# A change to a kernel

A Trainium2 kernel in Tile. Each change is traced through the code before it is run; then its result is given, and at the end why.

## The inputs

From the reference program:

~~~python
D_MODEL = 1024
BATCH = 1
SEQ = 512
DEPTH = 1
CHUNK = 64
N_MEM = 256
EPS = 1e-6
NEG_INF = -1e30
N_NORMS = 6
BRANCH_DIM = D_MODEL // 2
N_BRANCH = 3
HEAD_DIM = 64
A_Q_HEADS = BRANCH_DIM // HEAD_DIM
A_KV_HEADS = 2
A_GROUP = A_Q_HEADS // A_KV_HEADS
A_Q_DIM = A_Q_HEADS * HEAD_DIM
A_KV_DIM = A_KV_HEADS * HEAD_DIM
WINDOW = 128
WINDOW_CHUNKS = WINDOW // CHUNK
ATT_BLOCK = 128
SGU_CHUNK = 128
SGU_GROUPS = 4
SGU_DIM = BRANCH_DIM
SGU_GROUP_DIM = SGU_DIM // SGU_GROUPS
POOL_WINDOWS = (2, 4, 8, 16)
POOL_GROUPS = 4
POOL_DIM = BRANCH_DIM
POOL_GROUP_DIM = POOL_DIM // POOL_GROUPS
IN_SIZES = (A_Q_DIM, A_KV_DIM, A_KV_DIM, SGU_DIM, SGU_DIM, POOL_DIM, N_BRANCH * D_MODEL)
IN_DIM = A_Q_DIM + 2 * A_KV_DIM + 2 * SGU_DIM + POOL_DIM + N_BRANCH * D_MODEL
MEM_HEADS = 4
MEM_HEAD_DIM = 128
MEM_DIM = MEM_HEADS * MEM_HEAD_DIM
D_FF = 4 * D_MODEL
MLA_HEADS = 8
MLA_Q_RANK = 384
MLA_KV_RANK = 256
MLA_NOPE_DIM = 64
MLA_ROPE_DIM = 32
MLA_V_DIM = 64
FOX_HEADS = 8
def setup_inputs(seed=0):
    out = dict(first_inputs(seed))
    for name, value in second_inputs(seed + 1).items():
        if name != "x":
            out[name + "_2"] = value
    return out
def setup_inputs(seed=0):
    import zlib
    import numpy as np
    out = dict(_drawn_inputs(seed))
    spreads = {}
    factors = {'attn_sinks': 8.0,
     'b_ada_2': 8.0,
     'norm1_g_2': 8.0,
     'mla_qa_g_2': 8.0,
     'mla_kva_g_2': 8.0,
     'w_uq_2': 4.902,
     'mla_q_g_2': 8.0,
     'mla_k_g_2': 8.0,
     'fox_q_g_2': 8.0,
     'fox_k_g_2': 8.0,
     'b_f_2': 4.184,
     'norm2_g_2': 8.0}
    for name, (base, spread) in spreads.items():
        noise = np.random.default_rng([zlib.crc32(name.encode()), seed]).standard_normal(out[name].shape)
        drawn = base * np.exp(spread * noise) if base else spread * noise
        out[name] = __import__('jax').numpy.asarray(drawn.astype(out[name].dtype))
    for name, factor in factors.items():
        out[name] = (out[name] * factor).astype(out[name].dtype)
    return out
~~~

## The kernel

This version passes the check below. Parts that the changes do not touch are left out, as marked.

~~~python
import math
from contextlib import ExitStack
import numpy as np
import concourse.bass as bass
import concourse.tile as tile
from concourse import mybir
from concourse._compat import with_exitstack
import concourse._compat as _compat
def _warn_once_fixed(msg, *args, **kwargs):
    kwargs.pop("level", None)
    pass
_compat.warn_once_per_call_stack = _warn_once_fixed
_compat.log.warn_once_per_call_stack = _warn_once_fixed
try:
    import concourse.bass as _b
    _b.log.warn_once_per_call_stack = _warn_once_fixed
except Exception:
    pass
FT = mybir.dt.float32
FR = mybir.dt.float32r
BF = mybir.dt.bfloat16
F16 = mybir.dt.float16
I32 = mybir.dt.int32
U32 = mybir.dt.uint32
AF = mybir.ActivationFunctionType
OP = mybir.AluOpType
AX = mybir.AxisListType
PSUM = bass.MemoryType.PSUM
DRAM = bass.MemoryType.DRAM
S = 512
D = 1024
KT = 8
EPS = 1e-6
NEG = -1e30
P_LAYOUT = [
# ... lines 36 to 44 left out
P_N = _n
C_LAYOUT = [
# ... lines 47 to 54 left out
C_N = _n
# ... lines 56 to 58 left out
    def put(name, a):
        a = np.asarray(a, f)
        c[:, C_COL[name]:C_COL[name] + a.shape[1]] = a
# ... lines 62 to 82 left out
def pack_fm(w, tiles):
    k = w.shape[0] // 128
    cols = np.concatenate(tiles)
    a = w[:, cols].reshape(k, 128, len(tiles), 128)
    return np.ascontiguousarray(a.transpose(2, 1, 0, 3))
def rng_tiles(lo, hi):
    return [np.arange(i, i + 128) for i in range(lo, hi, 128)]
def col(v):
    return np.asarray(v).reshape(-1, 128).T
# ... lines 92 to 146 left out
    def put(name, b):
        b = np.asarray(b)
        b = b.reshape(128, -1)
        p[:, P_COL[name]:P_COL[name] + b.shape[1]] = b
# ... lines 151 to 179 left out
def tile_kernel(ctx, tc, I, out):
    nc = tc.nc
    V, A, G, T = nc.vector, nc.scalar, nc.gpsimd, nc.tensor
    per = ctx.enter_context(tc.tile_pool(name="per", bufs=1))
    dram = ctx.enter_context(tc.tile_pool(name="dram", bufs=1, space=DRAM))
    class Pools:
        pass
    pl = Pools()
    def open_psum(**bufs):
        st = ExitStack()
        pl.psum = st.enter_context(tc.tile_pool(name="psum", bufs=1, space=PSUM, reuse_waits="tile"))
        pl.banks = bufs
        return st
    def ps(name, tag, shape=(128, 512)):
        return pl.psum.tile(list(shape), FT, name=name, tag=tag, bufs=pl.banks[tag])
    x = per.tile([128, KT, S], FT, name="x")
    prm = per.tile([128, P_N], FT, name="prm")
    cst = per.tile([128, C_N], FT, name="cst")
    nc.sync.dma_start(x[:, 0], I["xT"][:, 0])
    nc.sync.dma_start(prm, I["params"])
    def P(name, j=0, n=1):
        return prm[:, P_COL[name] + j:P_COL[name] + j + n]
    def C(name, j=0, n=1):
        return cst[:, C_COL[name] + j:C_COL[name] + j + n]
    ident = C("ident", 0, 128)
    one = C("one")
    def g(name, dt=FT, shape=(128, 512)):
        return pl.g.tile(list(shape), dt, name=name, tag="g")
    def small(name, n, dt=FT):
        if n <= 8:
            return pl.sm.tile([128, n], dt, name=name, tag="s", bufs=40)
        return pl.sm.tile([128, n], dt, name=name, tag="sb", bufs=6)
    def split(h, l, src, scale=None, eng=None):
        if scale is None:
            A.activation(h, src, AF.Copy)
            (eng or V).tensor_tensor(l, src, h.bitcast(FT), op=OP.subtract)
        else:
            A.activation(h, src, AF.Copy, scale=scale)
            V.scalar_tensor_tensor(l, src, scale, h.bitcast(FT), op0=OP.mult, op1=OP.subtract)
    fillers = []
    count = [0]
    def fetch(ap, n=1024, eng=None):
        r = pl.w.tile([128, 1024], FT, name="wr", tag="wr", bufs=pl.nr)
        nc.sync.dma_start(r[:, :n], ap)
        h = pl.w.tile([128, 1024], FR, name="wh", tag="wh", bufs=pl.nh)
        l = pl.w.tile([128, 1024], FR, name="wl", tag="wl", bufs=pl.nh)
        split(h[:, :n], l[:, :n], r[:, :n], eng=eng)
        count[0] += 1
        if fillers and count[0] % 3 == 0:
            fillers.pop(0)()
        return h[:, :n], l[:, :n]
    def mm3(o, pairs):
        n = len(pairs)
        for j, ((wh, wl), (xh, xl)) in enumerate(pairs):
            T.matmul(o, wh, xh, start=j == 0, stop=False)
            T.matmul(o, wh, xl, start=False, stop=False)
            T.matmul(o, wl, xh, start=False, stop=j == n - 1)
    def linear(w, X, tag="mm"):
        h, l = w if isinstance(w, tuple) else fetch(w, len(X) * 128)
        h = h.rearrange("p (k c) -> p k c", c=128)
        l = l.rearrange("p (k c) -> p k c", c=128)
        o = ps("acc", tag)
        mm3(o, [((h[:, j], l[:, j]), X[j]) for j in range(len(X))])
        return o
    def linear2(w, X):
        k = len(X)
        h, l = w if isinstance(w, tuple) else fetch(w, 2 * k * 128)
        h = h.rearrange("p (m k c) -> p m k c", m=2, k=k)
        l = l.rearrange("p (m k c) -> p m k c", m=2, k=k)
        for a in range(2):
            o = ps("acc", "mm")
            mm3(o, [((h[:, a, j], l[:, a, j]), X[j]) for j in range(k)])
            yield o
    def ss_cols(o, sq, rhs):
        for t in range(sq.shape[-1] // 128):
            T.matmul(o[:, t], sq[:, t * 128:(t + 1) * 128], rhs, start=True, stop=True)
    def rsqrt_mean(dst, src, n, inv):
        v = small("vv", n)
        V.tensor_scalar(v, src, inv, EPS, op0=OP.mult, op1=OP.add)
        G.tensor_tensor(dst, v, mhalf[:, :n], op=OP.pow)
    def bcast(r, name, tag="tp", nt=4):
        o = ps(name, tag)
        for t in range(nt):
            T.transpose(o[:, t * 128:(t + 1) * 128], r[:, t:t + 1].to_broadcast([128, 128]), ident)
        return o
    def token_rstd(sq, dim, nt=4, name="rs"):
        o = ps(name + "_p", "tp")
        ov = o[:, :nt].rearrange("p (t c) -> p t c", c=1)
        ss_cols(ov, sq, one)
        r = small(name, nt)
        rsqrt_mean(r, o[:, :nt], nt, 1.0 / dim)
        return r
    class SumSq:
        def __init__(self, width=512, tag="sq"):
            self.acc, self.width, self.tag = None, width, tag
        def add(self, src):
            if self.width == 256:
                q = pl.bd.tile([128, 256], FT, name="sq", tag=self.tag, bufs=3)
            else:
                q = g("sq")
            A.activation(q, src, AF.Square)
            if self.acc is None:
                self.acc = q
            else:
                G.tensor_tensor(self.acc, self.acc, q, op=OP.add)
    st1 = ExitStack()
    pl.sm = st1.enter_context(tc.tile_pool(name="small", bufs=1))
    pl.w = st1.enter_context(tc.tile_pool(name="weights", bufs=1))
    pl.nr, pl.nh = 3, 4
    stg1 = ExitStack()
    pl.bd = stg1.enter_context(tc.tile_pool(name="boundary", bufs=1))
    pl.g = stg1.enter_context(tc.tile_pool(name="generic", bufs=32))
    sta = ExitStack()
    adp = sta.enter_context(tc.tile_pool(name="ada", bufs=1))
    st_ps = open_psum(mm=4, sc=2, tp=2)
    ada = {}
    def ada_unit(c, k):
        def run():
            r = pl.w.tile([128, 1024], FT, name="wr", tag="wr", bufs=pl.nr)
            nc.sync.dma_start(r, I["w_ada"][k * 128:(k + 1) * 128, c * 1024:(c + 1) * 1024])
            if k == 0:
                ada[c] = adp.tile([128, 1024], FT, name="adaacc", tag="adaacc", bufs=1)
# ... lines 302 to 310 left out
    ALL = slice(0, 512)
    HALVES = (slice(0, 256), slice(256, 512))
    class Gained:
        def __init__(self, j0):
            self.j0, self.X, self.R, self.ss = j0, [], None, {}
        def take(self, k, c=ALL):
            if len(self.X) == k:
                self.X.append((g("xh", FR), g("xl", FR)))
            h, l = self.X[k]
            split(h[:, c], l[:, c], x[:, k, c], P("g_norm", self.j0 + k))
            if k == 0:
                self.ss[c.start] = SumSq(c.stop - c.start, "sq2")
            self.ss[c.start].add(x[:, k, c])
        def finish(self, c=ALL):
            n = (c.stop - c.start) // 128
            r = token_rstd(self.ss[c.start].acc, D, nt=n, name="nr")
            rp = bcast(r, "nrb", nt=n)
            if self.R is None:
                self.R = g("R")
            V.tensor_copy(self.R[:, c], rp[:, :n * 128])
            return self.R
    class Collect:
        def __init__(self, j0, c=ALL):
            self.j0, self.c, self.n = j0, c, c.stop - c.start
            self.ys, self.ss = [], SumSq(self.n)
        def take(self, o, keep):
            if keep is not o:
                A.activation(keep, o, AF.Copy)
            self.ss.add(o)
            self.ys.append(keep)
        def finish(self, then):
            r = token_rstd(self.ss.acc, D, nt=self.n // 128, name="pr")
            rp = bcast(r, "prb", nt=self.n // 128)[:, :self.n]
            for k in range(KT):
                t = g("pt_")[:, :self.n]
                V.scalar_tensor_tensor(t, self.ys[k], P("g_norm", self.j0 + k), rp, op0=OP.mult, op1=OP.mult)
                (G if k in (2, 5) else V).tensor_tensor(x[:, k, self.c], x[:, k, self.c], t, op=OP.add)
                then(k, self.c)
    def part(X, c):
        return [(h[:, c], l[:, c]) for h, l in X]
    def linears_halved(ws_, X):
        os_ = [ps("acc", "mm") for _ in ws_]
        for c in HALVES:
            for (h, l), o in zip(ws_, os_):
                h_ = h.rearrange("p (k c) -> p k c", c=128)
                l_ = l.rearrange("p (k c) -> p k c", c=128)
                mm3(o[:, c], [((h_[:, j], l_[:, j]), p) for j, p in enumerate(part(X, c))])
        return os_
# ... lines 359 to 368 left out
    X = n0.X
    identb = per.tile([128, 128], BF, name="identb")
    V.tensor_copy(identb, ident)
    maskw = per.tile([128, 256], BF, name="maskw")
# ... lines 373 to 375 left out
    maskc = per.tile([128, 128], BF, name="maskc")
    io = per.tile([128, 128], FT, name="io")
    G.iota(io, pattern=[[1, 128]], base=0, channel_multiplier=-1, allow_small_or_imprecise_dtypes=True)
    V.tensor_scalar(maskc, io, 0.0, NEG, op0=OP.is_gt, op1=OP.mult)
    mhalf = per.tile([128, 64], FT, name="mhalf")
    G.memset(mhalf, -0.5)
    mod = per.tile([128, 48], FT, name="mod")
    silc = per.tile([128, 8], FT, name="silc")
    first_p = [linear(w, X) for w in w_first]
    R = n0.finish()
# ... lines 386 to 391 left out
    br = st2.enter_context(tc.tile_pool(name="branches", bufs=1))
    def proj_in(m):
        return linear(I["w_in"][m], X)
    def branch_tiles():
        h = br.tile([128, 4, 512], FR, name="bh", tag="bh", bufs=2)
        l = br.tile([128, 4, 512], FR, name="bl", tag="bl", bufs=2)
        return h, l
# ... lines 399 to 403 left out
    nc.sync.dma_start(bs, bass.AP(tensor=I["b_s"].tensor, offset=I["b_s"].offset, ap=[[0, 128], [128, 4], [1, 128]]))
    gs = g("gs")
    nc.sync.dma_start(gs, bass.AP(tensor=I["g_sgu"].tensor, offset=I["g_sgu"].offset, ap=[[0, 128], [1, 512]]))
    def gelu_in(o):
        z = g("suz")
        V.tensor_tensor(z, o, R, op=OP.mult)
        A.activation(z, z, AF.Gelu_apprx_tanh)
        return z
# ... lines 412 to 420 left out
        A.activation(z, o, AF.Square, accum_out=ss)
        r = small("rsv", 1)
        rsqrt_mean(r, ss, 1, 1.0 / 512)
        V.scalar_tensor_tensor(z, o, r, gs, op0=OP.mult, op1=OP.mult)
# ... lines 425 to 433 left out
        V.tensor_tensor(z, z, u[c], op=OP.mult)
# ... lines 435 to 438 left out
    for gi, w in enumerate((2, 4, 8, 16)):
        o = proj_in(14 + gi)
        c = br.tile([128, 528], FT, name="pc", tag="pc", bufs=2)
# ... lines 442 to 445 left out
        while step < w:
            lo += step
            b = br.tile([128, 528], FT, name="pb", tag="pb", bufs=2)
# ... lines 449 to 456 left out
        o = ps("po", "sc")
# ... lines 458 to 463 left out
        V.tensor_tensor(d, o, R, op=OP.mult)
# ... lines 465 to 468 left out
    V.tensor_tensor(vf, o, R, op=OP.mult)
# ... lines 470 to 474 left out
    NG = 8
# ... lines 476 to 478 left out
    def gate(j):
        if j >= len(order):
            return
        n, m = order[j]
        o = proj_in(18 + n * 8 + m)
        t = br.tile([128, 512], FT, name="gate", tag="gate", bufs=NG)
        V.tensor_tensor(t, o, R, op=OP.mult)
        A.activation(t, t, AF.Sigmoid)
        gate_of[n, m] = t
# ... lines 488 to 565 left out
    M = []
# ... lines 567 to 575 left out
    mp_ = st2.enter_context(tc.tile_pool(name="mem", bufs=1, reuse_waits="tile"))
    mem = mp_.tile([128, KT, 256], FT, name="mem")
    nc.sync.dma_start(mem, I["memT"])
    MX = []
    mh = mp_.tile([128, KT, 256], FR, name="mh_")
    ml = mp_.tile([128, KT, 256], FR, name="ml_")
# ... lines 582 to 588 left out
    Rm = mp_.tile([128, 256], FT, name="Rm")
    V.tensor_copy(Rm, rm_p[:, :256])
    mk = mp_.tile([128, 4, 256], FT, name="mk")
    mv = mp_.tile([128, 2, 512], FT, name="mv")
    n2 = Gained(16)
    y1.finish(n2.take)
    X = n2.X
# ... lines 596 to 599 left out
        o = ps("acc", "mm")
        mm3(o[:, :256], [((h[:, j], l[:, j]), MX[j]) for j in range(KT)])
        V.tensor_tensor(mk[:, m], o[:, :256], Rm, op=OP.mult)
    ov = [ps("acc", "mm"), ps("acc", "mm")]
# ... lines 604 to 616 left out
    R = n2.finish()
    sc_m = 1.0 / math.sqrt(128)
    OM = []
    qms, pms = {}, {}
    def mem_query(hd):
        o = linear(I["w_q_mem"][hd], X)
        qms[hd] = g("qm")
        V.tensor_tensor(qms[hd], o, R, op=OP.mult)
    def mem_scores(hd):
        p = pms[hd] = mp_.tile([128, 4, 256], FT, name="pm", tag="pm", bufs=2)
        for tp in range(2):
# ... lines 628 to 642 left out
    def mem_values(hd):
        p = pms[hd]
        pts = []
        for kb in range(2):
            pp = ps("ptm", "tp")
            for t in range(4):
                T.transpose(pp[:, t * 128:(t + 1) * 128], p[:, t, kb * 128:(kb + 1) * 128], ident)
# ... lines 650 to 652 left out
            else:
                A.activation(pt, pp, AF.Copy)
            pts.append(pt)
        o = ps("om", "tp")
        for kb in range(2):
            T.matmul(o, mv[:, kb, hd * 128:(hd + 1) * 128], pts[kb], start=kb == 0, stop=kb == 1)
        h, l = g("omh", FR), g("oml", FR)
        split(h, l, o)
        OM.append((h, l))
    mem_query(0)
    mem_query(1)
# ... lines 664 to 669 left out
    mem_values(3)
    ys = [g("y") for _ in range(KT)]
    n4 = Gained(32)
    for c in HALVES:
        y3 = Collect(24, c)
        m = 0
        for mp in range(4):
# ... lines 677 to 679 left out
            for a in range(2):
                o = ps("acc", "mm")
                mm3(o[:, c], [((h[:, a, j], l[:, a, j]), p) for j, p in enumerate(part(OM, c))])
                y3.take(o[:, c], ys[m][:, c])
                m += 1
# ... lines 685 to 687 left out
        R = n4.finish(c)
    X = n4.X
    first_p = linears_halved(w_next, X)
    st2.close()
    st3 = ExitStack()
    tab = st3.enter_context(tc.tile_pool(name="tables", bufs=1, reuse_waits="tile", side="right"))
    st2 = ExitStack()
    ff = st2.enter_context(tc.tile_pool(name="ffn", bufs=1, reuse_waits="tile"))
    yacc = ff.tile([128, KT, 512], FT, name="yacc")
    MAGIC = 12582912.0
# ... lines 698 to 700 left out
        V.tensor_scalar(ang, posf, invf, None, op0=OP.mult)
        kq = g("kq")
        V.tensor_scalar(kq, ang, 1.0 / (2.0 * math.pi), MAGIC, op0=OP.mult, op1=OP.add)
        V.tensor_scalar(kq, kq, MAGIC, None, op0=OP.subtract)
# ... lines 705 to 712 left out
        A.activation(cs, ang, AF.Sin, scale=0.5)
# ... lines 714 to 716 left out
    def table(sn, cs, a, b, sgn, more, name):
        bc = small("bc", 1)
        V.tensor_tensor(bc, b, sgn, op=OP.mult)
        ac = a
        if more is not None:
            ac = small("ac", 1)
            V.tensor_tensor(ac, a, more, op=OP.mult)
        t = tab.tile([128, 512], FT, name=name, tag=name)
        V.tensor_scalar(t, cs, ac, None, op0=OP.mult)
        V.scalar_tensor_tensor(t, sn, bc, t, op0=OP.mult, op1=OP.add)
        tabs[name] = t
    def rotary_tables():
        posi = g("posi", I32)
        nc.sync.dma_start(posi, bass.AP(tensor=I["pos"].tensor, offset=I["pos"].offset, ap=[[0, 128], [1, 512]]))
        posf = g("posf")
        V.tensor_copy(posf, posi)
        sn, cs = trig(posf, C("invf_e"))
        table(sn, cs, P("qa_e"), P("qb_e"), C("sgn_e"), P("ka_e"), "tq_e")
        sn, cs = trig(posf, C("invf_o"))
        table(sn, cs, P("qa_o"), P("qb_o"), C("sgn_o"), P("ka_o"), "tq_o")
        table(sn, cs, P("kpa"), P("kpb"), C("sgn_o"), None, "tk")
    for gr in range(4):
        U = []
        for m in range(8):
            j = gr * 8 + m
            o = first_p[j] if j < len(first_p) else linear(I["w_up"][j], X)
            z = g("uz")
            V.scalar_tensor_tensor(z, o, 0.0, R, op0=OP.max, op1=OP.mult)
            G.tensor_tensor(z, z, z, op=OP.mult)
            h = ff.tile([128, 512], FR, name="uh", tag="uh", bufs=10)
            l = ff.tile([128, 512], FR, name="ul", tag="ul", bufs=10)
            split(h, l, z)
            U.append((h, l))
        if gr == 3:
            break
        for m in range(KT):
            o = linear(I["w_down"][gr * 8 + m], U)
            if gr == 0:
                A.activation(yacc[:, m], o, AF.Copy)
            else:
                V.tensor_tensor(yacc[:, m], o, yacc[:, m], op=OP.add)
        if gr == 1:
            rotary_tables()
        if gr == 2:
            while fillers:
                fillers.pop(0)()
    class Modulated:
        def __init__(self, gname, sh, scl):
            self.g1 = small("g1", 8)
            self.sh = sh
            V.scalar_tensor_tensor(self.g1, mod[:, scl * 8:scl * 8 + 8], 1.0, P(gname, 0, 8), op0=OP.add, op1=OP.mult)
            self.X, self.ss = [], {}
        def take(self, k, c=ALL):
            if k == 0:
                self.ss[c.start] = SumSq(c.stop - c.start, "sq2")
            self.ss[c.start].add(x[:, k, c])
        def finish(self, c=ALL):
            n = c.stop - c.start
            r = token_rstd(self.ss[c.start].acc, D, nt=n // 128, name="mr")
            rp = bcast(r, "mrb", nt=n // 128)[:, :n]
            for k in range(KT):
                if len(self.X) == k:
                    self.X.append(pl.X())
                t = pl.bd.tile([128, 256], FT, name="mt", tag="mt", bufs=3)
                V.tensor_tensor(t, x[:, k, c], rp, op=OP.mult)
                A.activation(t, t, AF.Identity, scale=self.g1[:, k:k + 1],
                             bias=mod[:, self.sh * 8 + k:self.sh * 8 + k + 1])
                h, l = self.X[k]
                split(h[:, c], l[:, c], t)
    pl.X = lambda: (g("xh", FR), g("xl", FR))
    m1 = Modulated("norm1", 0, 1)
    for c in HALVES:
        y5 = Collect(40, c)
        for m in range(KT):
            h, l = fetch(I["w_down"][24 + m])
            h = h.rearrange("p (k c) -> p k c", c=128)
            l = l.rearrange("p (k c) -> p k c", c=128)
            o = ps("acc", "mm")
            mm3(o[:, c], [((h[:, j], l[:, j]), p) for j, p in enumerate(part(U, c))])
            V.tensor_tensor(yacc[:, m, c], o[:, c], yacc[:, m, c], op=OP.add)
            y5.take(yacc[:, m, c], yacc[:, m, c])
        if c.start:
            w_next = [fetch(I["w_in2"][m]) for m in (3, 4, 0, 1)]
        y5.finish(m1.take)
        m1.finish(c)
    X = m1.X
    first_p = linears_halved(w_next, X)
    st2.close()
    sta.close()
    st2 = ExitStack()
    at = st2.enter_context(tc.tile_pool(name="attn", bufs=1, reuse_waits="tile"))
    def low_rank(ws_, gname, dim, name):
        parts, acc = [], SumSq()
        for j, w in enumerate(ws_):
            o = linear(w, X) if len(w.shape) == 3 else w
            h, l = g(name + "h", FR), g(name + "l", FR)
            split(h, l, o, P(gname, j))
            acc.add(o)
            parts.append((h, l))
        r = at.tile([128, 4], FT, name=name + "r", tag=name + "r")
        o = ps("lr_p", "tp")
        ss_cols(o[:, :4].rearrange("p (t c) -> p t c", c=1), acc.acc, one)
        rsqrt_mean(r, o[:, :4], 4, 1.0 / dim)
        return parts, r
# ... lines 821 to 826 left out
    A.activation(sq, o, AF.Square)
    sskpe_p = ps("sskpe", "tp")
    ss_cols(sskpe_p[:, :4].rearrange("p (t c) -> p t c", c=1), sq, C("kpe"))
    sskpe = small("sskpe", 4)
    V.tensor_copy(sskpe, sskpe_p[:, :4])
    kp = g("kp")
    V.tensor_tensor(kp, misc, tabs["tk"], op=OP.mult)
    kr_p = ps("kr_p", "tp")
    T.matmul(kr_p, C("krep", 0, 128)[0:64], kp[0:64], start=True, stop=True)
    krot = at.tile([128, 512], FT, name="krot")
    A.activation(krot, kr_p, AF.Copy)
    rckv_p = bcast(rckv, "rckvb")
    Rckv = g("Rckv")
# ... lines 840 to 843 left out
    kn = []
    sk_p = ps("sk_p", "tp")
    for m in range(4):
        o = ps("acc", "mm")
        mm3(o, [((h[:, m, k], l[:, m, k]), CKV[k]) for k in range(2)])
        zz = at.tile([128, 512], FT, name="kn", tag="kn", bufs=4)
        V.tensor_tensor(zz, o, Rckv, op=OP.mult)
        s = g("kns")
        A.activation(s, zz, AF.Square)
        ss_cols(sk_p[:, m * 8:m * 8 + 8].rearrange("p (t c) -> p t c", c=2), s, C("half", 0, 2))
        kn.append(zz)
    ks = small("ks", 32)
    V.tensor_tensor(ks.rearrange("p (m t c) -> p m t c", m=4, t=4),
                    sk_p[:, :32].rearrange("p (m t c) -> p m t c", m=4, t=4),
                    sskpe[:, None, :, None].to_broadcast([128, 4, 4, 2]), op=OP.add)
    rk = at.tile([128, 32], FT, name="rk", tag="rk")
# ... lines 860 to 863 left out
    vmla = at.tile([128, 4, 512], FT, name="vmla")
    for t in range(4):
        tk = slice(t * 128, (t + 1) * 128)
        o = ps("acc", "mm")
        mm3(o, [((CKV[k][0][:, tk], CKV[k][1][:, tk]), (h[:, k], l[:, k])) for k in range(2)])
        A.activation(vmla[:, t], o, AF.Copy, scale=rckv[:, t:t + 1])
    fq, fk = [], []
    rf = at.tile([128, 64], FT, name="rf", tag="rf")
# ... lines 872 to 881 left out
    vfox = at.tile([128, 4, 512], FT, name="vfox")
# ... lines 883 to 890 left out
    selb = at.tile([24, 8], BF, name="selb")
    fc = at.tile([24, 512], BF, name="fc", tag="fc")
    nfc = at.tile([24, 512], BF, name="nfc", tag="nfc")
# ... lines 894 to 905 left out
        A.activation(e, e, AF.Exp, scale=-1.0)
        V.tensor_scalar(d, e, 2.0, None, op0=OP.add)
        V.reciprocal(d, d)
        V.tensor_tensor(e, e, d, op=OP.mult)
        V.tensor_tensor(d, e, e, op=OP.mult)
# ... lines 911 to 913 left out
        V.scalar_tensor_tensor(pz, pz, 1.0, e, op0=OP.add, op1=OP.mult)
        V.tensor_scalar(z, z, 0.0, None, op0=OP.min)
# ... lines 916 to 931 left out
    SEG = [0, 128, 384, 768]
    PSEG = [0, 512, 896, 1152]
    ATT = {}
    def scores(i, score, rq):
        bankC, bankA, bankB = ps("sC", "sc"), ps("sA", "sc"), ps("sB", "sc")
        s = [bankA[:, 0:128], bankB[:, 0:256], bankA[:, 128:512], bankC[:, 0:512]]
        p = at.tile([128, 1280], FT, name="ap", tag="ap", bufs=3)
# ... lines 939 to 957 left out
    def values(j, vt_, o):
        pts = []
        for a in range(2):
            p = ATT.pop(2 * j + a)
            pt = at.tile([128, 1280], FT, name="apt", tag="apt", bufs=2)
# ... lines 963 to 982 left out
    st_ps = open_psum(mm=3, sc=3, tp=2)
    Q, wuq, fgain = {}, {}, small("fg", 1)
    V.scalar_tensor_tensor(fgain, P("fox_q"), 0.125, P("fox_k"), op0=OP.mult, op1=OP.mult)
    def fox_norm(zt, c0, gain, name):
        o = ps("fb_p", "tp")
        rx = g("rx")
        A.activation(rx.rearrange("p (t c) -> p t c", c=64), rf[:, c0:c0 + 8, None].to_broadcast([128, 8, 64]), AF.Copy)
        for t in range(4):
            T.transpose(o[:, t * 128:(t + 1) * 128], rx[:, t * 128:(t + 1) * 128], ident)
        y = g(name)
        if gain is None:
            V.tensor_tensor(y, zt, o, op=OP.mult)
        else:
            V.scalar_tensor_tensor(y, zt, gain, o, op0=OP.mult, op1=OP.mult)
        return y
# ... lines 998 to 1011 left out
        qp = ps("acc", "mm")
# ... lines 1013 to 1021 left out
        V.tensor_tensor(v, v, rcq, op=OP.mult)
# ... lines 1023 to 1028 left out
        nr, rr = (hi, lo) if a else (lo, hi)
        V.tensor_tensor(kh[nr], kn[j][nr], kb_p[nr], op=OP.mult)
        V.tensor_tensor(kh[rr], krot[rr], kb_p[rr], op=OP.mult)
# ... lines 1032 to 1035 left out
            def score(dst, t):
                T.matmul(dst, qn[:, t * 128:(t + 1) * 128], kn_[:, :(t + 1) * 128], start=True, stop=False)
# ... lines 1038 to 1040 left out
            def score(dst, t):
                n = (t + 1) * 128
                T.matmul(dst, qn[rows, t * 128:(t + 1) * 128], kn_[rows, :n], start=True, stop=False)
                one_hd = selb[:, hd:hd + 1]
                T.matmul(dst, one_hd.to_broadcast([24, 128]), nfc[:, :n], start=False, stop=False)
                T.matmul(dst, fc[:, t * 128:(t + 1) * 128], one_hd.to_broadcast([24, n]), start=False, stop=False)
        scores(i, score, rq)
    O = []
    def pair_values(j):
        o = ps("o2", "mm")
        values(j, vmla if j < 4 else vfox, o)
        h, l = g("oh", FR), g("ol", FR)
        split(h, l, o)
        O.append((h, l))
    prepare(0)
    prepare(1)
    for i in range(16):
        head_scores(i)
        prepare(i + 2)
        if i == 2:
            forget_gates()
        if i % 2 == 0 and i:
            pair_values(i // 2 - 1)
    pair_values(7)
    st2.close()
    st3.close()
    hs = ExitStack()
    hx = hs.enter_context(tc.tile_pool(name="h2", bufs=1, reuse_waits="tile", side="right"))
    pl.X = lambda: (hx.tile([128, 512], FR, name="hh", tag="hh", bufs=8),
                    hx.tile([128, 512], FR, name="hl", tag="hl", bufs=8))
    m2 = Modulated("norm2", 3, 4)
    for c in HALVES:
        for m in range(KT):
            h, l = fetch(I["w_o"][m])
            h = h.rearrange("p (k c) -> p k c", c=128)
            l = l.rearrange("p (k c) -> p k c", c=128)
            o = ps("acc", "mm")
            mm3(o[:, c], [((h[:, j], l[:, j]), p) for j, p in enumerate(part(O, c))])
            V.scalar_tensor_tensor(x[:, m, c], o[:, c], mod[:, 16 + m:17 + m], x[:, m, c], op0=OP.mult, op1=OP.add)
            m2.take(m, c)
        if c.start:
            w_next = [fetch(I["w_pq"][m]) for m in range(3)]
        m2.finish(c)
    X = m2.X
    first_p = linears_halved(w_next, X)
    stg1.close()
    st_ps.close()
    NT, ND = 128, 384
    DENSE = slice(NT, 512)
    stg1 = ExitStack()
    pl.g = stg1.enter_context(tc.tile_pool(name="generic2", bufs=4, reuse_waits="tile"))
    sp = stg1.enter_context(tc.tile_pool(name="sparse", bufs=1, reuse_waits="tile"))
    st_ps = open_psum(mm=3, sc=3, tp=2)
    XD = part(X, DENSE)
    AHEAD = [e for e in range(128) if e % 4 < 2]
    NB = len(AHEAD)
    Gd = dram.tile([32, 128, 12, 4, 32], FT, name="Gd")
    stash = dram.tile([NB, 128, ND], FT, name="stash")
    def up(e2, dst, eng=None):
        h, l = fetch(I["peer_u"][e2], eng=eng)
        h = h.rearrange("p (k c) -> p k c", c=128)
        l = l.rearrange("p (k c) -> p k c", c=128)
        o = ps("acc", "mm")[:, :ND]
        mm3(o, [((h[:, j], l[:, j]), XD[j]) for j in range(KT)])
        A.activation(dst, o, AF.Gelu_apprx_tanh)
    def ua():
        return pl.g.tile([128, ND], FT, name="ua", tag="ua")
    st2 = ExitStack()
    rt = st2.enter_context(tc.tile_pool(name="route", bufs=1, reuse_waits="tile"))
    st4 = ExitStack()
    rs = st4.enter_context(tc.tile_pool(name="scores", bufs=1, reuse_waits="tile", side="right"))
    iota = C("iota", 0, 128)
    iota4 = rt.tile([128, 128, 4], F16, name="iota4")
    V.tensor_copy(iota4, iota[:, :, None].to_broadcast([128, 128, 4]))
    iotab = rt.tile([128, 16], BF, name="iotab")
    V.tensor_copy(iotab, iota[:, :16])
    BIGN = -3.0e38
    v16s = [rt.tile([128, 16, 16], FT, name="v16", tag="v16", bufs=4) for _ in range(4)]
    i16s = [rt.tile([128, 16, 16], U32, name="i16", tag="i16", bufs=4) for _ in range(4)]
    for b in range(4):
        QP = []
        for m in range(b * 4, b * 4 + 4):
            o = first_p[m] if m < 3 else linear(I["w_pq"][m], X)
            z = rs.tile([128, 512], FT, name="qp", tag="qp", bufs=8)
            A.activation(z, o, AF.Copy)
            QP.append(z)
        skT = rs.tile([128, 4, 128], FT, name="skT", tag="skT", bufs=2)
        nc.sync.dma_start(skT, I["skT"][:, b * 4:b * 4 + 4])
        for tt in range(4):
            v16, i16 = v16s[tt], i16s[tt]
            o = ps("scp", "sc")
            sc = rs.tile([128, 4, 128], FT, name="scr", tag="scr", bufs=2)
            for a in range(4):
                T.matmul(o[:, a * 128:(a + 1) * 128], QP[a][:, tt * 128:(tt + 1) * 128], skT[:, a], start=True, stop=True)
            A.activation(sc.rearrange("p a n -> p (a n)"), o, AF.Copy)
            for a in range(4):
                hp = b * 4 + a
                V.max(v16[:, hp, 0:8], sc[:, a])
                V.max_index(i16[:, hp, 0:8], v16[:, hp, 0:8], sc[:, a])
                V.match_replace(sc[:, a], v16[:, hp, 0:8], sc[:, a], BIGN)
                V.max(v16[:, hp, 8:16], sc[:, a])
                V.max_index(i16[:, hp, 8:16], v16[:, hp, 8:16], sc[:, a])
    st4.close()
    htok = sp.tile([128, 1024], FT, name="htok")
    for q4 in range(2):
        o = ps("ht_p", "tp")
        for j in range(4):
            h, l = X[q4 * 4 + j]
            oj = o[:, j * 128:(j + 1) * 128]
            T.matmul(oj, h.bitcast(FT)[:, :NT], ident, start=True, stop=False)
            T.matmul(oj, l.bitcast(FT)[:, :NT], ident, start=False, stop=True)
        A.activation(htok[:, q4 * 512:(q4 + 1) * 512], o, AF.Copy)
    urow, vrow = (sp.tile([128, 128], I32, name=n) for n in ("urow", "vrow"))
    sgate, sdot = (sp.tile([128, 128], FT, name=n) for n in ("sgate", "sdot"))
    ysp = sp.tile([128, 1024], FT, name="ysp")
    v_rows = I["peer_v"].rearrange("a b d -> (a b) d")
    def row_of(table, rows, k):
        r = sp.tile([128, 1024], FT, name="row", tag="row", bufs=NROW)
        G.indirect_dma_start(out=r, out_offset=None, in_=table,
                             in_offset=bass.IndirectOffsetOnAxis(ap=rows[:, k:k + 1], axis=0))
        return r
    def sparse_u(k):
        r = row_of(I["peer_u_rows"], urow, k)
        V.scalar_tensor_tensor(r, r, 1.0, htok, op0=OP.mult, op1=OP.mult, accum_out=sdot[:, k:k + 1])
    def sparse_w(h):
        c = slice(h * 16, h * 16 + 16)
        A.activation(sdot[:, c], sdot[:, c], AF.Gelu_apprx_tanh)
        V.tensor_tensor(sgate[:, c], sgate[:, c], sdot[:, c], op=OP.mult)
    def sparse_v(k):
        r = row_of(v_rows, vrow, k)
        if k == 0:
            V.tensor_scalar(ysp, r, sgate[:, 0:1], None, op0=OP.mult)
        else:
            V.scalar_tensor_tensor(ysp, r, sgate[:, k:k + 1], ysp, op0=OP.mult, op1=OP.add)
    NROW, NS_AHEAD, NS_U, NS_V = 5, 1, 2, 1
    units = []
    for h in range(9):
        for k in range(16):
            if h < 8:
                units.append((sparse_u, h * 16 + k))
            if h:
                units.append((sparse_v, h * 16 - 16 + k))
        if h < 8:
            units.append((sparse_w, h))
    def sparse(n):
        while n > 0 and units:
            f, k = units.pop(0)
            f(k)
            n -= f is not sparse_w
    st4 = ExitStack()
    rg = st4.enter_context(tc.tile_pool(name="gates", bufs=1, reuse_waits="tile", side="right"))
    for tt in range(4):
        v16, i16 = v16s[tt], i16s[tt]
        ib = rt.tile([128, 16, 16], BF, name="ib", tag="ib", bufs=1)
# ... lines 1195 to 1197 left out
        cand = rt.tile([128, 8, 80], FT, name="cand", tag="cand", bufs=1)
# ... lines 1199 to 1203 left out
        ts_ = rt.tile([128, 8, 16], FT, name="ts_", tag="ts_", bufs=1)
        pi = rt.tile([128, 8, 16], U32, name="pi", tag="pi", bufs=1)
# ... lines 1206 to 1211 left out
        def small3(name, dt=FT):
            return rt.tile([128, 128], dt, name=name, tag=name, bufs=1)
        pf, fl, w8, jj, ii = (small3(n) for n in ("pf", "fl", "w8", "jj", "ii"))
        V.tensor_copy(pf, pi.rearrange("p h k -> p (h k)"))
        V.tensor_scalar(fl, pf, 0.125, 1.4375, op0=OP.mult, op1=OP.subtract)
        V.tensor_scalar(fl, fl, MAGIC, MAGIC, op0=OP.add, op1=OP.subtract)
        V.tensor_scalar(w8, pf, 72.0, 0.0, op0=OP.subtract, op1=OP.max)
        V.scalar_tensor_tensor(ii, fl, 0.0, w8, op0=OP.max, op1=OP.add)
        V.scalar_tensor_tensor(jj, fl, -8.0, pf, op0=OP.mult, op1=OP.add)
        V.scalar_tensor_tensor(jj, jj, 8.0, w8, op0=OP.subtract, op1=OP.subtract)
        V.tensor_scalar(fl, pf, 8.0, 8.0, op0=OP.is_ge, op1=OP.mult)
        V.tensor_tensor(jj, jj, fl, op=OP.add)
        V.tensor_scalar(fl, pf, 16.0, 8.0, op0=OP.is_ge, op1=OP.mult)
        V.tensor_tensor(jj, jj, fl, op=OP.subtract)
        iv = ib.rearrange("p (h s) k -> p h s k", s=2)
        E = []
        for side, rank in ((0, ii), (1, jj)):
# ... lines 1229 to 1231 left out
            for h in range(8):
                oh = rt.tile([128, 16, 16], BF, name="oh", tag="oh", bufs=2)
# ... lines 1234 to 1236 left out
                V.reduce_sum(e[:, h * 16:(h + 1) * 16], oh, axis=AX.X)
            E.append(e)
        ex = sgate if tt == 0 else small3("ex")
        exv = ex.rearrange("p (h k) -> p h k", k=16)
# ... lines 1241 to 1243 left out
        V.reduce_sum(sm, exv, axis=AX.X)
        V.reciprocal(sm, sm)
        V.tensor_tensor(exv, exv, sm[:, :, None].to_broadcast([128, 8, 16]), op=OP.mult)
        if tt == 0:
# ... lines 1248 to 1251 left out
            continue
        tp_ = ps("rt_p", "sc")
        for j, src in enumerate((E[0], E[1], ex)):
            T.transpose(tp_[:, j * 128:(j + 1) * 128], src, ident)
        et = rt.tile([128, 2, 128], F16, name="et", tag="et", bufs=2)
        A.activation(et, tp_[:, :256].rearrange("p (a t) -> p a t", a=2), AF.Copy)
        gsc = rt.tile([128, 128], FT, name="gsc", tag="gsc", bufs=2)
        gh, gl = (rt.tile([128, 128], F16, name=n, tag=n, bufs=2) for n in ("gh", "gl"))
        V.tensor_scalar(gsc, tp_[:, 256:384], 16384.0, None, op0=OP.mult)
        V.tensor_copy(gh, gsc)
        V.tensor_tensor(gl, gsc, gh, op=OP.subtract)
        B8 = [128, 2, 128, 4]
        def by_token(v, t):
            return v[:, t:t + 8].rearrange("p (g t) -> p g t", t=4)[:, :, None, :].to_broadcast(B8)
        for bl in range(4):
            stg = rg.tile([128, 128, 32], FT, name="stg", tag="stg", bufs=2)
            for t8 in range(4):
                t = bl * 32 + t8 * 8
                o1, o2, o3 = (rg.tile(B8, F16, name=n, tag=n, bufs=2) for n in ("oh1", "oh2", "oh3"))
# ... lines 1271 to 1275 left out
                for g4 in range(2):
                    gp = ps("gp", "tp").rearrange("p (t e) -> p t e", t=4)
                    for a in range(4):
                        T.matmul(gp[:, a], o1[:, g4, :, a], o3[:, g4, :, a], start=True, stop=False)
                        T.matmul(gp[:, a], o1[:, g4, :, a], o2[:, g4, :, a], start=False, stop=True)
                    t4 = t8 * 8 + g4 * 4
                    A.activation(stg[:, :, t4:t4 + 4].rearrange("p e t -> p t e"), gp, AF.Copy, scale=1.0 / 16384)
            nc.sync.dma_start(Gd[:, :, tt * 4 - 4 + bl].rearrange("g p e t -> p g e t"),
                              stg.rearrange("p (g e) t -> p g e t", e=4))
    in_order = tc.manual_schedule(engines={nc.gpsimd.engine})
    in_order.__enter__()
    for i, e2 in enumerate(AHEAD):
        t = ua()
        up(e2, t, G)
        nc.sync.dma_start(stash[i], t)
        sparse(NS_AHEAD)
    st4.close()
    st2.close()
    st2 = ExitStack()
    ex_ = st2.enter_context(tc.tile_pool(name="experts", bufs=1, reuse_waits="tile"))
    acc = ex_.tile([128, KT, ND], FT, name="pacc")
    def leave(m, y, c):
        V.scalar_tensor_tensor(y, y, mod[:, 40 + m:41 + m], x[:, m, c], op0=OP.mult, op1=OP.add)
        nc.sync.dma_start(out[:, m, c], y)
    def sparse_out():
        for m in range(KT):
            o = ps("yt_p", "tp")[:, :NT]
            T.transpose(o, ysp[:, m * 128:(m + 1) * 128], ident)
            y = ex_.tile([128, NT], FT, name="yo", tag="yo", bufs=2)
            A.activation(y, o, AF.Copy)
            leave(m, y, slice(0, NT))
    for gr in range(32):
        Gt = ex_.tile([128, 12, 4, 32], FT, name="Gt", tag="Gt", bufs=2)
        nc.sync.dma_start(Gt, Gd[gr])
        W = []
        for j in range(4):
            e2 = gr * 4 + j
            a = ua()
            if e2 in AHEAD:
                nc.sync.dma_start(a, stash[AHEAD.index(e2)])
                sparse(NS_V)
            else:
                up(e2, a, G)
                sparse(NS_U)
            V.tensor_tensor(a.rearrange("p (b t) -> p b t", t=32), a.rearrange("p (b t) -> p b t", t=32),
                            Gt[:, :, j], op=OP.mult)
            h = ex_.tile([128, ND], FR, name="ah", tag="ah", bufs=4)
            l = ex_.tile([128, ND], FR, name="al", tag="al", bufs=4)
            split(h, l, a)
            W.append((h, l))
        if gr == 30:
            sparse(1000)
        if gr == 31:
            sparse_out()
        for half in range(2):
            VV = []
            for jj in range(2):
                r = pl.w.tile([128, 1024], FT, name="wr", tag="wr", bufs=pl.nr)
                e2 = gr * 4 + 2 * jj
                nc.sync.dma_start(r.rearrange("p (e c) -> p e c", e=2),
                                  I["peer_v"][e2:e2 + 2, :, half * 512:half * 512 + 512].rearrange("e p c -> p e c"))
                h = ex_.tile([128, 1024], FR, name="vh", tag="vh", bufs=4)
                l = ex_.tile([128, 1024], FR, name="vl", tag="vl", bufs=4)
                split(h, l, r)
                VV.append((h, l))
            for m in range(half * 4, half * 4 + 4):
                o = ps("po", "sc")[:, :ND]
                pairs = []
                for j in range(4):
                    c = (j % 2) * 512 + (m % 4) * 128
                    h, l = VV[j // 2]
                    pairs.append(((h[:, c:c + 128], l[:, c:c + 128]), W[j]))
                mm3(o, pairs)
                if gr == 0:
                    A.activation(acc[:, m], o, AF.Copy)
                else:
                    V.tensor_tensor(acc[:, m], o, acc[:, m], op=OP.add)
                if gr == 31:
                    leave(m, acc[:, m], DENSE)
    in_order.__exit__(None, None, None)
    st2.close()
    st_ps.close()
    stg1.close()
    hs.close()
    st1.close()
def kernel(**inputs):
    import concourse.bacc as _bacc
# ... lines 1363 to 1365 left out
    arrays = {f"in_{n}_dram": np.ascontiguousarray(a) for n, a in lay_out({k: np.asarray(v) for k, v in inputs.items()}).items()}
    nc = _bacc.Bacc("TRN2", target_bir_lowering=False, num_devices=1)
    I = {n[3:-5]: nc.dram_tensor(n, a.shape, _mybir.dt.from_np(a.dtype), kind="ExternalInput").ap()
         for n, a in arrays.items()}
    out = nc.dram_tensor("out_0_dram", (128, KT, S), FT, kind="ExternalOutput").ap()
# ... lines 1371 to 1376 left out
~~~

## The check

Each version is built for the chip and then run in the instruction-level simulator with its race detector on. The run must end, and the outputs must be finite and agree with the reference within bounds. A version can fail by a data race, a semaphore race, a deadlock, NaN or inf, wrong values, a read of memory that it has not written, or a refusal by the build. The simulator fills memory that was never written with NaN and refuses most reads of bytes that still belong to an earlier tile. Tile gives a tile its slot at its first write; tiles of one tag take their slots in the order in which the code first writes them, while other ready work may be reordered; a deadlock over slots is found when the kernel is built.

## Change 1, to the kernel above

~~~diff
--- before.py
+++ after.py
@@ -752,9 +752,9 @@
         for m in range(KT):
             o = linear(I["w_down"][gr * 8 + m], U)
             if gr == 0:
-                A.activation(yacc[:, m], o, AF.Copy)
+                A.activation(yacc[m], o, AF.Copy)
             else:
-                V.tensor_tensor(yacc[:, m], o, yacc[:, m], op=OP.add)
+                V.tensor_tensor(yacc[m], o, yacc[m], op=OP.add)
         if gr == 1:
             rotary_tables()
         if gr == 2:
@@ -1172,7 +1172,8 @@
             V.tensor_scalar(ysp, r, sgate[:, 0:1], None, op0=OP.mult)
         else:
             V.scalar_tensor_tensor(ysp, r, sgate[:, k:k + 1], ysp, op0=OP.mult, op1=OP.add)
-    NROW, NS_AHEAD, NS_U, NS_V = 5, 1, 2, 1
+    NROW, NW, NS_AHEAD, NS_U, NS_V = 4, 8, 1, 2, 2
+    VPOOL = ((1, 1),)
     units = []
     for h in range(9):
         for k in range(16):
@@ -1282,8 +1283,6 @@
                     A.activation(stg[:, :, t4:t4 + 4].rearrange("p e t -> p t e"), gp, AF.Copy, scale=1.0 / 16384)
             nc.sync.dma_start(Gd[:, :, tt * 4 - 4 + bl].rearrange("g p e t -> p g e t"),
                               stg.rearrange("p (g e) t -> p g e t", e=4))
-    in_order = tc.manual_schedule(engines={nc.gpsimd.engine})
-    in_order.__enter__()
     for i, e2 in enumerate(AHEAD):
         t = ua()
         up(e2, t, G)
@@ -1291,20 +1290,24 @@
         sparse(NS_AHEAD)
     st4.close()
     st2.close()
+    st_ps.close()
     st2 = ExitStack()
     ex_ = st2.enter_context(tc.tile_pool(name="experts", bufs=1, reuse_waits="tile"))
-    acc = ex_.tile([128, KT, ND], FT, name="pacc")
+    st_ps = open_psum(mm=2, sc=2, keep=4)
+    KEEP = (0, 2, 4, 6)
+    acc = {m: ex_.tile([128, ND], FT, name="acc%d" % m) for m in range(KT) if m not in KEEP}
+    kept = {m: ps("kept", "keep")[:, :ND] for m in KEEP}
     def leave(m, y, c):
         V.scalar_tensor_tensor(y, y, mod[:, 40 + m:41 + m], x[:, m, c], op0=OP.mult, op1=OP.add)
         nc.sync.dma_start(out[:, m, c], y)
     def sparse_out():
         for m in range(KT):
-            o = ps("yt_p", "tp")[:, :NT]
+            o = ps("yt_p", "sc")[:, :NT]
             T.transpose(o, ysp[:, m * 128:(m + 1) * 128], ident)
             y = ex_.tile([128, NT], FT, name="yo", tag="yo", bufs=2)
             A.activation(y, o, AF.Copy)
             leave(m, y, slice(0, NT))
-    for gr in range(32):
+    def weigh(gr):
         Gt = ex_.tile([128, 12, 4, 32], FT, name="Gt", tag="Gt", bufs=2)
         nc.sync.dma_start(Gt, Gd[gr])
         W = []
@@ -1319,40 +1322,55 @@
                 sparse(NS_U)
             V.tensor_tensor(a.rearrange("p (b t) -> p b t", t=32), a.rearrange("p (b t) -> p b t", t=32),
                             Gt[:, :, j], op=OP.mult)
-            h = ex_.tile([128, ND], FR, name="ah", tag="ah", bufs=4)
-            l = ex_.tile([128, ND], FR, name="al", tag="al", bufs=4)
+            h = ex_.tile([128, ND], FR, name="ah", tag="ah", bufs=NW)
+            l = ex_.tile([128, ND], FR, name="al", tag="al", bufs=NW)
             split(h, l, a)
             W.append((h, l))
-        if gr == 30:
-            sparse(1000)
-        if gr == 31:
-            sparse_out()
-        for half in range(2):
-            VV = []
-            for jj in range(2):
-                r = pl.w.tile([128, 1024], FT, name="wr", tag="wr", bufs=pl.nr)
-                e2 = gr * 4 + 2 * jj
-                nc.sync.dma_start(r.rearrange("p (e c) -> p e c", e=2),
-                                  I["peer_v"][e2:e2 + 2, :, half * 512:half * 512 + 512].rearrange("e p c -> p e c"))
-                h = ex_.tile([128, 1024], FR, name="vh", tag="vh", bufs=4)
-                l = ex_.tile([128, 1024], FR, name="vl", tag="vl", bufs=4)
-                split(h, l, r)
-                VV.append((h, l))
-            for m in range(half * 4, half * 4 + 4):
-                o = ps("po", "sc")[:, :ND]
-                pairs = []
-                for j in range(4):
-                    c = (j % 2) * 512 + (m % 4) * 128
-                    h, l = VV[j // 2]
-                    pairs.append(((h[:, c:c + 128], l[:, c:c + 128]), W[j]))
-                mm3(o, pairs)
-                if gr == 0:
-                    A.activation(acc[:, m], o, AF.Copy)
-                else:
-                    V.tensor_tensor(acc[:, m], o, acc[:, m], op=OP.add)
-                if gr == 31:
-                    leave(m, acc[:, m], DENSE)
-    in_order.__exit__(None, None, None)
+        return W
+    with tc.manual_schedule(engines={nc.gpsimd.engine}):
+        W_next = weigh(0)
+        for gr in range(32):
+            W = W_next
+            if gr < 31:
+                W_next = weigh(gr + 1)
+            if gr == 29:
+                sparse(1000)
+            if gr == 30:
+                sparse_out()
+            for half in range(2):
+                VV = []
+                for jj in range(2):
+                    r = pl.w.tile([128, 1024], FT, name="wr", tag="wr", bufs=pl.nr)
+                    e2 = gr * 4 + 2 * jj
+                    nc.sync.dma_start(r.rearrange("p (e c) -> p e c", e=2),
+                                      I["peer_v"][e2:e2 + 2, :, half * 512:half * 512 + 512].rearrange("e p c -> p e c"))
+                    h = ex_.tile([128, 1024], FR, name="vh", tag="vh", bufs=4)
+                    l = ex_.tile([128, 1024], FR, name="vl", tag="vl", bufs=4)
+                    split(h, l, r, eng=G if (half, jj) in VPOOL else V)
+                    VV.append((h, l))
+                for m in range(half * 4, half * 4 + 4):
+                    o = kept[m] if m in KEEP else ps("po", "sc")[:, :ND]
+                    for j in range(4):
+                        c = (j % 2) * 512 + (m % 4) * 128
+                        wh, wl = (p[:, c:c + 128] for p in VV[j // 2])
+                        xh, xl = W[j]
+                        first, last = j == 0 and (m not in KEEP or gr == 0), j == 3 and (m not in KEEP or gr == 31)
+                        T.matmul(o, wh, xh, start=first, stop=False, skip_group_check=m in KEEP)
+                        T.matmul(o, wh, xl, start=False, stop=False, skip_group_check=m in KEEP)
+                        T.matmul(o, wl, xh, start=False, stop=last, skip_group_check=m in KEEP)
+                    if m in KEEP:
+                        if gr < 31:
+                            continue
+                        y = ua()
+                        V.scalar_tensor_tensor(y, o, mod[:, 40 + m:41 + m], x[:, m, DENSE], op0=OP.mult, op1=OP.add)
+                        nc.sync.dma_start(out[:, m, DENSE], y)
+                        continue
+                    if gr == 0:
+                        A.activation(acc[m], o, AF.Copy)
+                    else:
+                        V.tensor_tensor(acc[m], o, acc[m], op=OP.add)
+                    if gr == 31:
+                        leave(m, acc[m], DENSE)
     st2.close()
     st_ps.close()
     stg1.close()
~~~

### Trace

1. The diff, hunk by hunk.
 - FFN loop, `gr` 0 to 2: `yacc[:, m]` becomes `yacc[m]` as the `A.activation` output, the `V.tensor_tensor` output and its second input. `o` is a PSUM tile of tag "mm".
 - Constants: `NROW` 5 to 4, new `NW = 8`, `NS_V` 1 to 2, new `VPOOL = ((1, 1),)`.
 - The manual schedule of GpSimd no longer covers the `AHEAD` loop.
 - `st_ps` is closed after `AHEAD` and reopened with mm=2, sc=2, keep=4. `acc` becomes a dict of [128, 384] tiles for m = 1, 3, 5, 7; `kept` is a dict of PSUM views for m = 0, 2, 4, 6.
 - `sparse_out` takes its PSUM tile from tag "sc" instead of "tp".
 - The expert loop becomes `weigh(gr)`, called one group ahead; "ah" and "al" get 8 slots.
 - The down projection is rewritten: one split goes to GpSimd, the kept sums stay open in PSUM over 32 groups, and `acc[m]` replaces `acc[:, m]`.

2. First hunk: what is `yacc`? The line is `yacc = ff.tile([128, KT, 512], FT, name="yacc")`, with `KT = 8`. The diff does not touch it, so it stays one three-dimensional tile and not a dict. Indexing follows the numpy style, first index on dim 0, and dim 0 is the partition axis. So `yacc[m]` selects partition m and leaves [8, 512], where `yacc[:, m]` gave [128, 512].

3. First trip, `gr` = 0, m = 0. `o = linear(...)` returns `ps("acc", tag)`, whose default shape is (128, 512). The activation is then `A.activation(yacc[0], o, AF.Copy)`: output [8, 512] = 4096 elements, input [128, 512] = 65536 elements. Are the two shapes compatible under any reading? If dim 0 of the view were taken as partitions there would be 8 against 128. If partition 0 were kept as a single partition, it would be 1 partition with 4096 elements against 128 with 512. Neither agrees. The Trainium skill's SBUF page says that a compute operand's partitions come from dim 0 alone, stepping exactly one row of the tensor, and that the instruction carries one channel count. In the first reading dim 0 steps 512 elements inside a row of 4096, which is itself an illegal partition step. The operand is not legal in either reading.

4. Middle trips. At `gr` = 1, m = 3: `V.tensor_tensor(yacc[3], o, yacc[3], op=OP.add)`, with output and second input [8, 512] and first input [128, 512]. It is the same mismatch. At `gr` = 2, m = 7 it is `yacc[7]`, also [8, 512]. An index such as 7 is within 128 partitions, so it is not the index bound that stops it. `gr` = 3 breaks before this loop.

5. Does another line turn `yacc` into something for which `yacc[m]` has shape [128, 512]? The later half-wise code still says `V.tensor_tensor(yacc[:, m, c], o[:, c], yacc[:, m, c], op=OP.add)`, which needs the three-dimensional tile. Lines 698 to 700 are left out, but a dict there would break that later line. So the mismatch stands, and it comes while the kernel is being traced, before anything runs.

6. Correctness if nothing refused it: the bytes of `yacc[:, m, c]` on partitions 8 to 127 would have no writer before the half-wise add reads them. That is a read of unwritten memory, but it lies after the refusal.

7. Expert PSUM: 2 + 2 + 4 = 8 banks of 2 KiB, the whole PSUM. Is any tag still asked for that no longer exists? `up` uses "mm", `po` uses "sc", `sparse_out` now uses "sc", `kept` uses "keep". No "tp" request remains after the reopening. This closes.

8. Kept groups: four tiles, each in a bank of its own. At `gr` = 0, j = 0, `first` is true and clears that bank's bits; for `gr` 1 to 31 no `first` comes for m in `KEEP`, and `last` comes at `gr` = 31, j = 3. Could another `first_mm` clear those bits? By the Trainium skill's PSUM page it clears only the bank that holds its output, and "mm" and "sc" tiles lie in other banks. At `gr` = 31 VectorE reads `o` after the stop matmul, a dependency that Tile tracks. This closes.

9. `acc` dict: for odd m, `acc[m]` is [128, 384] against `o` [128, 384]; `gr` = 0 writes it by `A.activation` before `gr` = 1 adds. Here the new index is right, because `acc` really is a dict. This is the contrast with `yacc`.

10. Slots of "ah": `weigh(0)` writes slots 0 to 3, `weigh(1)` 4 to 7, and `weigh(2)` needs 0 to 3 again, released by the matmuls of `gr` = 0, which the code writes earlier. GpSimd's ordered queue holds the `VPOOL` split of `gr` = 0 before the work of `weigh(2)`. No cycle is seen.

11. Sparse units: 128 + 128 counted units. `AHEAD` takes 64, and each group takes 2·2 + 2·2 = 8, so after 24 groups all 256 are gone. `sparse(1000)` at `gr` = 29 finds none, and `sparse_out` at 30 follows the last write of `ysp`. GpSimd's split reads `r` and writes `l` in SBUF only, which is legal.

12. Space: "ah"/"al" add 8·1536 = 12288 bytes, `acc` shrinks by 6144, "row" by 4096; growth is 2048 bytes, and the total cannot be formed.

13. Weighing: the expert rewrite shows no fault in the printed lines. The first hunk gives [8, 512] operands against [128, 512], certain on every schedule and met while instructions are traced; the unwritten read behind it comes only later. The forecast is that the build refuses the kernel at `A.activation(yacc[m], o, AF.Copy)`.

Verdict before the run: the build refuses it (chance of passing: 2 in 100).

### Result

The version was refused by the build.

~~~text
AssertionError: activation partition size mismatch: AP[0] has 8 partitions, AP[1] has 128 partitions
  line 1390, in kernel: tile_kernel(tc, I, out)
  line 755, in tile_kernel: A.activation(yacc[m], o, AF.Copy)
~~~

## Trying a fix

Steps 2 and 3 found it: AP[0] with 8 partitions is the output `yacc[m]`, whose leading axis is `KT`, and AP[1] with 128 is `o`. The first hunk dropped the partition slice. Both lines need `yacc[:, m]`; `acc[m]` stays, since `acc` is a dict.

~~~diff
--- before.py
+++ after.py
@@ -753,7 +753,7 @@
             o = linear(I["w_down"][gr * 8 + m], U)
             if gr == 0:
-                A.activation(yacc[m], o, AF.Copy)
+                A.activation(yacc[:, m], o, AF.Copy)
             else:
-                V.tensor_tensor(yacc[m], o, yacc[m], op=OP.add)
+                V.tensor_tensor(yacc[:, m], o, yacc[:, m], op=OP.add)
         if gr == 1:
             rotary_tables()
~~~

Every operand of the two lines is [128, 512] again, and all of `yacc` is written before the half-wise add reads it. The patch itself brings no new risk. The expert rewrite is built for the first time: its PSUM tags fill exactly 8 banks, and its SBUF growth of 2048 bytes per partition meets a total that cannot be formed. The slot order shows no cycle, so a pass is likely. Chance of passing: 90 in 100.

The patched version passed the check.

The run confirms that restoring `yacc[:, m]` in both lines cures the fault and adds no order. It gives up nothing of the expert rewrite, which passed as a whole; no run tested one of its hunks alone. That the SBUF total fits and that the slots do not deadlock is now shown by the build. The patched version was not run on a chip. The printed code shows no further place to mend.

## Why change 1 failed

A compute operand takes its partitions from dim 0 alone, as the Trainium skill's SBUF page states; that the operands of an activation must agree in partition count comes from the message. Before the change, the slice `:` on dim 0 kept all the partitions in the view and `m` fell on the `KT` axis. The `V.tensor_tensor` line was never reached in the failing build.

On a chip. The build refuses this version, so no program exists and nothing reaches a chip.

The trace in hindsight. The forecast was right. Step 3 decided it, at the very line that the build refused; its first reading is the builder's. Its last sentence goes too far: in the second reading, one partition with 4096 elements would be a legal operand by itself, and only its pairing with the 128 partitions of `o` would be wrong. Step 12's net figure holds: 12288 for "ah" and "al", minus 6144 for `acc`, minus 4096 for "row", is 2048 bytes per partition, summed over the pools `sp` and `ex_`, which are both open in the expert loop. The passing run of the patched version settles the doubts of steps 7 to 12 for the build and the simulator, since the repair leaves those lines alone.

To carry over. When an index changes from `t[:, m]` to `t[m]`, check whether `t` is still an SBUF or PSUM tile, whose dim 0 is the partition axis, or has become a dict; here `acc` became one and `yacc` did not.
